# A change to a kernel

A Trainium2 kernel in Tile. Each change is traced through the code before it is run; then its result is given, and at the end why.

## The inputs

From the reference program:

~~~python
D_MODEL = 1024
BATCH = 1
SEQ = 256
DEPTH = 2
CHUNK = 64
Q_BLOCK = 128
P_DIM = 256
MLA_HEADS = 8
MLA_NOPE = 64
MLA_ROPE = 32
MLA_V = 64
Q_LORA = 256
KV_LORA = 256
ROPE_BASE = 10000.0
SB_HEADS = 8
SB_DIM = 64
FOX_HEADS = 16
FOX_DIM = 64
D_FF = ((-(-8 * D_MODEL // 3)) + 255) // 256 * 256
DEEPNORM_ALPHA = (2.0 * DEPTH) ** 0.25
DEEPNORM_BETA = (8.0 * DEPTH) ** -0.25
N_EVEN = (DEPTH + 1) // 2
N_ODD = DEPTH // 2
IN_A = Q_LORA + KV_LORA + MLA_ROPE
IN_B = 3 * SB_HEADS * SB_DIM
IN_C = 3 * FOX_HEADS * FOX_DIM + FOX_HEADS
MIX_A = MLA_HEADS * MLA_V + SB_HEADS * SB_DIM
MIX_C = FOX_HEADS * FOX_DIM
DEPTH_2 = 1
D_MIX = D_MODEL
RET_HEADS = 4
RET_DK = 128
RET_DV = 128
RET_CHUNK = 128
NSA_HEADS = 8
NSA_KV_GROUPS = 2
NSA_HPG = NSA_HEADS // NSA_KV_GROUPS
NSA_DH = 64
CMP_LEN = 32
CMP_STRIDE = 16
CMP_HID = 256
SEL_BLOCK = 64
SEL_TOPN = 16
WINDOW = 512
FORCED_SCORE = 1e9
ROPE_THETA = 10000.0
PEER_HEADS = 8
PEER_NKEYS = 128
PEER_TOPK = 16
PEER_DQ = 256
def setup_inputs(seed=0):
    out = dict(first_inputs(seed))
    for name, value in second_inputs(seed + 1).items():
        if name != "x":
            out[name + "_2"] = value
    return out
def setup_inputs(seed=0):
    import zlib
    import numpy as np
    out = dict(_drawn_inputs(seed))
    spreads = {}
    factors = {'a_q_norm': 8.0,
     'a_kv_norm': 8.0,
     'ple_b_gate': 8.0,
     'b_ada_2': 3.448,
     'g_norm_mix_2': 8.0,
     'pe_cmp_k_2': 8.0,
     'pe_cmp_v_2': 8.0,
     'w_cmp_k1_2': 3.569,
     'b_cmp_k1_2': 8.0,
     'w_cmp_k2_2': 3.546,
     'b_cmp_v1_2': 40.966,
     'g_norm_ffn_2': 7.647,
     'g_norm_final_2': 7.789}
    for name, (base, spread) in spreads.items():
        noise = np.random.default_rng([zlib.crc32(name.encode()), seed]).standard_normal(out[name].shape)
        drawn = base * np.exp(spread * noise) if base else spread * noise
        out[name] = __import__('jax').numpy.asarray(drawn.astype(out[name].dtype))
    for name, factor in factors.items():
        out[name] = (out[name] * factor).astype(out[name].dtype)
    return out
~~~

## The kernel

This version passes the check below. Parts that the changes do not touch are left out, as marked.

~~~python
import math
from contextlib import ExitStack
import numpy as np
# ... lines 4 to 13 stand in the diff
PSUM = bass.MemoryType.PSUM
# ... lines 15 to 20 stand in the diff
NF = DFF // 128
W2C = [4, 4, 4, 4, 4, 2]
A_GROUPS = [352, 352, 352]
C_GROUPS = [400, 384, 256]
M_GROUPS = [384, 408, 512, 512, 512, 512, 512]
VEC = {}
_n = 0
for _k, _w in (("ln1g0", 8), ("ln1b0", 8), ("ln2g0", 8), ("ln2b0", 8), ("ln1g1", 8), ("ln1b1", 8),
               ("ln2g1", 8), ("ln2b1", 8), ("qn", 2), ("kvn", 2), ("gmix", 8), ("gffn", 8),
               ("bada", 48), ("c", 8), ("pek", 16), ("pev", 16)):
    VEC[_k] = (_n, _w)
    _n += _w
NVEC = _n
ROWS = ["ln1g0", "ln1b0", "ln2g0", "ln2b0", "pleb0", "ln1g1", "ln1b1", "ln2g1", "ln2b1", "pleb1",
        "bga1", "bga2", "gfin", "misc"]
CON = {}
CON_W = {}
for _c, _items in (("conP", (("ident", 128), ("ones", 128), ("iota", 128))),
                   ("con0", (("chunk", 128), ("pastT", 128), ("past01", 128), ("negtri", 128), ("mlatab", 256),
# ... lines 40 to 48 left out
def constants():
    f = np.float32
    out = {c: np.zeros((128, n), f) for c, n in CON_W.items()}
    def put(k, a):
        c, o, w = CON[k]
        a = np.asarray(a, f)
        out[c][:a.shape[0], o:o + w] = a.reshape(a.shape[0], w)
    i = np.arange(128)
    put("ident", np.eye(128))
    put("ones", np.ones((128, 128)))
# ... lines 59 to 70 left out
    def tok(a):
        return a.reshape(2, 128, -1).transpose(1, 0, 2)
# ... lines 73 to 75 left out
    put("mlatab", np.concatenate([np.ones((64, 256)), c.T, c.T, -s.T, s.T], 0))
# ... lines 77 to 88 left out
    put("iota", np.broadcast_to(i, (128, 128)))
# ... lines 90 to 93 left out
    t = np.arange(256).reshape(2, 128).T
# ... lines 95 to 105 left out
def feat(w, per):
    K, N = w.shape
    kc, nf = K // 128, N // 128
    a = w.reshape(kc, 128, nf, 128).transpose(2, 1, 0, 3)
    return np.ascontiguousarray(
        a.reshape(nf // per, per, 128, kc, 128).transpose(0, 2, 1, 3, 4).reshape(nf // per, 128, per * kc * 128))
def tokm(w, kper):
    K, N = w.shape
    return np.ascontiguousarray(
        w.reshape(K // 128 // kper, kper, 128, N).transpose(0, 2, 1, 3).reshape(K // 128 // kper, 128, kper * N))
def swap_half(a, axis=-1):
    x, y = np.split(a, 2, axis=axis)
    return np.concatenate([y, x], axis=axis)
def prep(z):
# ... lines 120 to 123 left out
    o["x_tm"] = np.ascontiguousarray(x.reshape(2, 128, D).transpose(1, 0, 2).reshape(128, 2 * D))
    o["x_T"] = np.ascontiguousarray(x.T.reshape(8, 128, 256).transpose(1, 0, 2).reshape(128, 2048))
    o["p_T"] = np.ascontiguousarray(z["p"][:, 0].transpose(0, 2, 1).reshape(2, 2, 128, 256)
                                    .transpose(0, 2, 1, 3).reshape(2, 128, 512))
    w = z["a_w_in"][0]
    cq, ckv, kr, sb = np.split(w, [256, 512, 544], axis=1)
    sb = sb.reshape(D, 3, 512)
# ... lines 131 to 134 left out
    qk = np.stack([sb[:, 0].reshape(D, 4, 128), sb[:, 1].reshape(D, 4, 128)], 2).reshape(D, 1024)
    o["a_sb"] = feat(qk, 2)
    uq = z["a_w_uq"][0].reshape(256, 8, 96)
    uq = np.concatenate([uq, swap_half(uq[:, :, 64:])], 2).reshape(256, 1024)
    o["a_uq"] = feat(uq, 8)
    o["a_ukv"] = feat(z["a_w_ukv"][0], 8)
    w = z["a_w_out"][0].reshape(8, 128, D)[[0, 1, 2, 4, 5, 6, 3, 7]].reshape(D, D)
    o["a_out"] = np.concatenate([tokm(w[:, :512], 4), tokm(w[:, 512:], 4)], 0)
    w = z["c_w_in"][0]
    qkv, fl = w[:, :3072].reshape(D, 3, 1024), w[:, 3072:]
# ... lines 145 to 148 left out
    qk = np.stack([qkv[:, 0].reshape(D, 8, 128), qkv[:, 1].reshape(D, 8, 128)], 2).reshape(D, 2048)
    o["c_qk"] = feat(qk, 2)
    o["c_out"] = np.concatenate([tokm(z["c_w_out"][0][:, :512], 4), tokm(z["c_w_out"][0][:, 512:], 4)], 0)
    for l in range(2):
        w13 = np.stack([z["ffn_w1"][l].reshape(D, NF, 128), z["ffn_w3"][l].reshape(D, NF, 128)], 2).reshape(D, 2 * DFF)
        o[f"f13_{l}"] = feat(w13, 2)
        w2 = z["ffn_w2"][l]
        ch = np.zeros((2, 6, 128, 2048), np.float32)
        for h in range(2):
            k = 0
            for i, n in enumerate(W2C):
                ch[h, i, :, :n * 512] = tokm(w2[k * 128:(k + n) * 128, h * 512:(h + 1) * 512], n)[0]
                k += n
        o[f"f2_{l}"] = ch.reshape(12, 128, 2048)
        g = z["ple_w_gate"][l]
        o[f"pg_{l}"] = np.concatenate([tokm(g[:, :512], 4), tokm(g[:, 512:], 4)], 0)
        pp = z["ple_w_proj"][l]
        o[f"pp_{l}"] = np.concatenate([tokm(pp[:, :512], 2), tokm(pp[:, 512:], 2)], 0)
    o["ada"] = np.ascontiguousarray(z["w_ada_2"][0].reshape(4, 2, 128, 6, 1024).transpose(3, 0, 2, 1, 4).reshape(24, 128, 2048))
    w = z["w_in_2"][0]
    sp = np.split(w, np.cumsum([512, 512, 512, 512, 512, 128, 128, 128, 128, 128, 128]), axis=1)
    rq, rk, rv, rg, nq, kc, vc, ks, vs, kw, vw, gt = sp
    gt = gt.reshape(D, 8, 3)
    nq = np.stack([nq[:, :256].reshape(D, 4, 64), nq[:, 256:].reshape(D, 4, 64)], 2).reshape(D, 512)
    for i, a in enumerate([np.concatenate([kc, ks, kw], 1), np.concatenate([vc, vs, vw, gt.reshape(D, 24)], 1), nq, rq, rk, rv, rg]):
        o[f"m_g{i}"] = tokm(a, 4)
    for n in "kv":
        o[f"cw1{n}"] = np.ascontiguousarray(z[f"w_cmp_{n}1_2"][0].reshape(16, 128, 256).transpose(1, 0, 2).reshape(128, 4096))
        o[f"cw2{n}"] = np.ascontiguousarray(z[f"w_cmp_{n}2_2"][0].reshape(2, 128, 64).transpose(1, 0, 2).reshape(128, 128))
    w = z["w_out_2"][0]
    nsa = w[512:].reshape(2, 4, 64, D).transpose(1, 0, 2, 3).reshape(512, D)
    w = np.concatenate([nsa, w[:512]], 0)
    o["m_out"] = np.concatenate([tokm(w[:, :512], 4), tokm(w[:, 512:], 4)], 0)
    o["pq"] = feat(z["w_peer_q_2"][0], 2)
# ... lines 183 to 189 stand in the diff
        vec[:, off:off + w_] = a
    def col(a):
        return a.reshape(-1, 128).T
    for l in range(2):
        for nm in ("ln1", "ln2"):
            put(f"{nm}g{l}", col(z[f"{nm}_g"][l]))
            put(f"{nm}b{l}", col(z[f"{nm}_b"][l]))
    put("qn", col(z["a_q_norm"][0]))
    put("kvn", col(z["a_kv_norm"][0]))
    put("gmix", col(z["g_norm_mix_2"][0]))
    put("gffn", col(z["g_norm_ffn_2"][0]))
    put("bada", col(z["b_ada_2"][0]))
    put("c", col(z["c_2"][0]))
    put("pek", z["pe_cmp_k_2"][0].reshape(16, 2, 64).transpose(1, 2, 0).reshape(128, 16))
    put("pev", z["pe_cmp_v_2"][0].reshape(16, 2, 64).transpose(1, 2, 0).reshape(128, 16))
    o["vec"] = vec
    rows = np.zeros((len(ROWS), D), np.float32)
    for l in range(2):
        for nm in ("ln1", "ln2"):
# ... lines 209 to 211 left out
    b = z["b_ada_2"][0].reshape(6, D)
# ... lines 213 to 221 left out
def build(tc, nc, I, out, dbg=None):
    P = 128
    es = ExitStack()
    cp = es.enter_context(tc.tile_pool(name="cp", bufs=1))
    wp = es.enter_context(tc.tile_pool(name="wp", bufs=1))
    xp = es.enter_context(tc.tile_pool(name="xp", bufs=2))
    sp = es.enter_context(tc.tile_pool(name="sp", bufs=4))
    ps = es.enter_context(tc.tile_pool(name="ps", bufs=4, space=PSUM))
    dr = es.enter_context(tc.tile_pool(name="dr", bufs=1, space=DRAM))
    cnt = [0]
    def nm(s):
        cnt[0] += 1
        return f"{s}_{cnt[0]}"
    def acc():
        return ps.tile([P, 512], F32, tag="acc", name=nm("acc"))
    def mt():
        return ps.tile([P, 512], F32, tag="mt", name=nm("mt"))
    cons = {}
    def load_con(pool, k):
        cons[k] = pool.tile([P, CON_W[k]], F32, name=k)
        nc.sync.dma_start(cons[k], I[k])
    def C(k, rows=P):
        c, o, w = CON[k]
        return cons[c][:rows, o:o + w]
# ... lines 246 to 253 left out
    ga = cp.tile([P, 2, D], F32, name="ga")
    modT = cp.tile([P, 4, 8], F32, name="modT")
    def raw(src, n):
        r = wp.tile([P, 2048], F32, tag="wr", name=nm("wr"), bufs=4)
        nc.sync.dma_start(r[:, :n], src)
        return r
    def load(src, n, part, lo_eng=None, before=None, behind=None):
        if before is None:
            r = raw(src, n)
        else:
            r = wp.tile([P, 2048], F32, tag="wr", name=nm("wr"), bufs=4)
            for o in range(0, n, part):
                before(o // part)
                nc.sync.dma_start(r[:, o:o + part], src[:, o:o + part])
        parts = []
        for o in range(0, n, part):
            hi = wp.tile([P, 1024], F32R, tag="wh", name=nm("wh"), bufs=4)
            lo = wp.tile([P, 1024], F32R, tag="wl", name=nm("wl"), bufs=4)
            eng = dve if lo_eng is None else lo_eng[(o // part) % len(lo_eng)]
            i = act.copy(hi[:, :part], r[:, o:o + part])
            j = eng.tensor_sub(lo[:, :part], r[:, o:o + part], hi[:, :part].bitcast(F32))
            if behind:
                first = behind.pop(0) if isinstance(behind, list) else behind
                after(i, first[0])
                after(j, first[1])
            parts.append((hi[:, :part], lo[:, :part]))
        return parts
    def row(k, n=D):
        r = xp.tile([P, D], F32, tag="row", name=nm("row"), bufs=2)
        nc.sync.dma_start(r[:, :n], I["rows"][ROWS.index(k), :n].partition_broadcast(P))
        return r
    class Ordered:
        def __init__(self, eng, on):
            self.eng, self.on, self.last = eng, on, None
        def __getattr__(self, name):
            f = getattr(self.eng, name)
            def issue(*args, **kw):
                inst = f(*args, **kw)
                if self.on:
                    after(inst, self.last)
                self.last = inst
                return inst
            return issue
    pe, dve, act, pool_ = (Ordered(e, e is nc.tensor) for e in (nc.tensor, nc.vector, nc.scalar, nc.gpsimd))
# ... lines 298 to 302 left out
    def mm(o, l, r, start, stop):
        pe.matmul(o, l, r, start=start, stop=stop)
    def tr(o, i):
        pe.transpose(o, i, C("ident"))
    def mm3(o, lh, ll, rh, rl, first, last):
        mm(o, lh, rh, start=first, stop=False)
        mm(o, lh, rl, start=False, stop=False)
        mm(o, ll, rh, start=False, stop=last)
    def put_hl(h, l, src):
        act.copy(h, src)
        return dve.tensor_sub(l, src, h.bitcast(F32))
# ... lines 314 to 316 left out
    tp = es.enter_context(tc.tile_pool(name="tp", bufs=1))
    Z = {}
# ... lines 319 to 322 left out
    def tsl(tt):
        return slice(tt * 128, (tt + 1) * 128)
    def csl(half):
        return slice(half * 512, (half + 1) * 512)
    def TX(T):
        def f(k, tt):
            h, l = T[k // 2]
            return h[:, k % 2, tsl(tt)], l[:, k % 2, tsl(tt)]
        return f
    def token_major(T, srcs, widths_kc, n, cb, K=8, hook=None, tail=0, before=None, lo_eng=None, behind=None,
                    between=None):
        banks = [acc(), acc()]
        last = []
        k = 0
        for src, kc in zip(srcs, widths_kc):
            for h, l in load(src, kc * n, 2 * n, lo_eng, None if k else before, behind):
                for kk in range(2):
                    if hook and k in hook:
                        hook[k]()
                    s = slice(kk * n, (kk + 1) * n)
                    if k >= K - tail:
                        last.append((k, h[:, s], l[:, s]))
                    else:
                        for tt in range(2):
                            mm3(banks[tt][:, :n], *T(k, tt), h[:, s], l[:, s], k == 0, k == K - 1)
                    k += 1
        for tt in range(2):
            if tt and between:
                between()
            for k, h, l in last:
                mm3(banks[tt][:, :n], *T(k, tt), h, l, k == 0, k == K - 1)
            cb(tt, banks[tt])
    def group8(T, name, n, cb, hook=None, before=None, **how):
        token_major(TX(T), [I[name][0], I[name][1]], [4, 4], n, cb, hook=hook, before=before, **how)
    def feat_pair(T, src=None, bank=None, w=None, by_k=False, between=None):
        b = (bank or acc)()
        w = w or load(src, 2048, 1024)
        for a, k in [(a, k) for k in range(8) for a in range(2)] if by_k else [(a, k) for a in range(2) for k in range(8)]:
# ... lines 361 to 364 left out
            mm3(b[:, a * 256:(a + 1) * 256], h[:, tsl(k)], l[:, tsl(k)], xh[:, k % 2], xl[:, k % 2],
# ... lines 366 to 369 left out
        after(act.activation(r, var, AF.Sqrt, bias=eps, scale=scale), prev)
        dve.reciprocal(r, r)
        return r
    def transposed(src, g=None, b=None, between=None):
        T = T_tiles(range(4))
        ms = [mt().rearrange("p (k t) -> p k t", k=2) for _ in range(4)]
        for tt in range(2):
# ... lines 377 to 429 left out
    def layer_norm(r, grow, brow, between=None):
        parts = (slice(0, 384), slice(384, 768))
        rest = slice(768, D)
        for tt in range(2):
# ... lines 434 to 452 left out
        for half in range(2):
# ... lines 454 to 457 left out
    def new_x():
        return xp.tile([P, 2, D], F32, tag="x", name=nm("x"))
# ... lines 460 to 463 left out
    def logits(q, k, mask, rows=128):
        banks = [mt(), mt()]
        parts = ((0, 128), (128, 256))
# ... lines 467 to 494 left out
    def softmax_pair(q, k, scale, mask, gate=None, rows=128):
        banks = logits(q, k, mask, rows)
        pt = Z["ap"].tile([P, 2, 384], F32, tag="P", name=nm("P"), bufs=2)
# ... lines 498 to 587 left out
        (h, lo), (wh, wl) = ple["x"], ple["w"]
        for tt in range(2):
# ... lines 590 to 593 left out
    def ffn_ple(x, l, ada_ids, gb):
        with tc.tile_pool(name=f"ff{l}", bufs=1) as fp:
            gh = fp.tile([P, NF, 256], F32R, tag="gh", name=nm("gh"))
            gl = fp.tile([P, NF, 256], F32R, tag="gl", name=nm("gl"))
            pr = ple["out"] = fp.tile([P, 2, D], F32, tag="pr", name=nm("pr"))
# ... lines 599 to 654 left out
    xt0 = wp.tile([P, 2048], F32, tag="wr", name="xt0", bufs=4)
# ... lines 656 to 670 left out
    with tc.tile_pool(name="a0", bufs=1) as hp:
# ... lines 672 to 683 left out
        with tc.tile_pool(name="a0p", bufs=1) as pp0:
# ... lines 685 to 761 left out
        with tc.tile_pool(name="a0a", bufs=2) as ap:
# ... lines 763 to 838 left out
    with tc.tile_pool(name="a1", bufs=1) as hp:
# ... lines 840 to 921 left out
    def make(eng, first=None):
# ... lines 923 to 927 left out
        hi = wp.tile([P, 1024], F32R, tag="wh", name=nm("wh"), bufs=4)
        lo = wp.tile([P, 1024], F32R, tag="wl", name=nm("wl"), bufs=4)
# ... lines 930 to 935 left out
    with tc.tile_pool(name="a2", bufs=1) as hp:
# ... lines 937 to 944 left out
        def rope_tm(b, nh, d, cc, s_):
            A = hp.tile([P, 512], F32, tag="ropeA", name=nm("rA"), bufs=2)[:, :nh * d].rearrange("p (h d) -> p h d", h=nh)
# ... lines 947 to 958 left out
        sg = hp.tile([P, 2, 512], F32, name="sg")
        rqk = [hp.tile([P, 2, 512], F32, tag=f"rqk{i}", name=f"rqk{i}") for i in range(2)]
        rv = hp.tile([P, 2, 512], F32, name="rv")
        def cbm0(tt, b):
            A, Bt = rope_tm(b, 6, 64, ctab("nsac", tt), ctab("nsas", tt))
# ... lines 964 to 971 left out
        def cbm2(tt, b):
            A, Bt = rope_tm(b, 8, 64, ctab("nsac", tt), ctab("nsas", tt))
# ... lines 974 to 976 left out
        def cbrope(dst):
            def f(tt, b):
                A, Bt = rope_tm(b, 4, 128, ctab("retc", tt), ctab("rets", tt))
# ... lines 980 to 995 left out
        def blocks(n):
# ... lines 997 to 1005 left out
            for g in range(2):
                base = c2[:, g]
# ... lines 1008 to 1018 left out
        def hidden_sum(n):
            four = hp.tile([P, 256], F32, tag="hid4", name=nm("hid4"))
            act.copy(four, HID[n])
            b = mt()[:32, :256]
            mm(b, C("fold"), four, start=True, stop=True)
# ... lines 1024 to 1028 left out
        def compressed_T(n):
            hid = HID[n]
            hidT = hp.tile([P, 2, 128], F32, tag="hidT", name=nm("hidT"))
            m = mt()
            for a in range(2):
                pe.transpose(m[:, a * 32:(a + 1) * 32], hid[:, tsl(a)], C("ident")[:32, :32])
            for a in range(2):
                act.copy(hidT[:, a].rearrange("p (g j n) -> p g j n", g=2, j=4),
                               m[:, a * 32:(a + 1) * 32].rearrange("p (g n) -> p g n", g=2)[:, :, None, :].to_broadcast([P, 2, 4, 16]))
            HT[n] = hidT
        def compressed(n):
            hidT = HT[n]
            w2 = hp.tile([P, 2, 64], F32, tag="cw2", name=nm("cw2"))
            nc.sync.dma_start(w2.rearrange("p a n -> p (a n)"), I["cw2" + "kv"[n]])
            m = mt()
            if n == 0:
                for g in range(2):
                    for k in range(2):
                        mm(m[g * 64:(g + 1) * 64, :128], w2[:, k], hidT[:, k], start=(k == 0), stop=(k == 1))
                for j in range(4):
                    dve.tensor_mul(kcb[:, j], m[:, :128], C("cblk")[:, tsl(j)])
            else:
                for k in range(2):
                    mm(m[:, :64], hidT[:, k], w2[:, k], start=(k == 0), stop=(k == 1))
                for j in range(4):
                    for g in range(2):
                        dve.tensor_scalar(vcb[:, j, g * 64:(g + 1) * 64], m[:, :64],
                                                C("csel")[:, 4 * g + j:4 * g + j + 1], None, op0=ALU.mult)
        gv = gate.rearrange("p t (g j c) -> p t g j c", g=2, c=3)
        CS = {}
        def cmp_logits(tt):
            m = mt()[:, :128]
            for j in range(4):
                mm(m, nqT[:, j, tsl(tt)], kcb[:, j], start=(j == 0), stop=(j == 3))
            s = hp.tile([P, 8, 16], F32, tag="cs", name=nm("cs"), bufs=2)
            dve.tensor_add(s, m.rearrange("p (h n) -> p h n", h=8),
                                 C("cmask")[:, None, tt * 16:(tt + 1) * 16].to_broadcast([P, 8, 16]))
            mx = sp.tile([P, 8], F32, tag="cmx", name=nm("cmx"))
            dve.reduce_max(mx, s, axis=AX.X)
            dve.tensor_scalar(mx, mx, -1e20, None, op0=ALU.max)
            dve.tensor_sub(s, s, mx[:, :, None].to_broadcast([P, 8, 16]))
            act.activation(s, s, AF.Exp, scale=0.125)
            sm = sp.tile([P, 8], F32, tag="csm", name=nm("csm"))
            dve.reduce_sum(sm, s, axis=AX.X)
# ... lines 1073 to 1076 left out
            dve.tensor_mul(s, s, sm[:, :, None].to_broadcast([P, 8, 16]))
            CS[tt] = s
        def cmp_T():
            m = mt()
            for tt in range(2):
                tr(m[:, tsl(tt)], CS[tt].rearrange("p h n -> p (h n)"))
            act.copy(pcT, m[:, :256])
# ... lines 1084 to 1089 left out
        def nsa_pv(u, PT):
            j, br = divmod(u, 2)
            if br == 0:
                OB[j] = acc()[:, :256]
            pv(OB[j], PT, lambda kb, a: vsw[:, kb, br, a * 64:(a + 1) * 64], start=br == 0, stop=False)
            if br == 1:
                mm(OB[j], vcb[:, j], pcT, start=False, stop=True)
                finish_pair(oT, j, OB.pop(j))
        rT = []
        y = None
        py = []
        def ret_T(i):
            rT.append(hp.tile([P, 4, 256], F32, tag=f"m4{'ab'[i]}", name=nm("rT")))
            for j2 in range(2):
                tr4(rT[i][:, 2 * j2:2 * j2 + 2].rearrange("p a t -> p (a t)"),
                    [rqk[i][:, tt, tsl(2 * j2 + a)] for a in range(2) for tt in range(2)])
        RS = {}
        def ret_scores(h_):
            m = mt()
            mm(m[:, 0:256], rT[1][:, h_, :128], rT[0][:, h_], start=True, stop=True)
            mm(m[:, 256:384], rT[1][:, h_, 128:], rT[0][:, h_, 128:], start=True, stop=True)
            if h_ == 2:
                RS["t"] = xp.tile([P, 2, 512], F32, tag="row", name=nm("RS"), bufs=2)
            t = RS["t"][:, h_ - 2] if h_ >= 2 else hp.tile([P, 512], F32, tag=("c2", "blk")[h_], name=nm("RS"))
            dm = C("dmat")[:, h_ * 256:(h_ + 1) * 256]
# ... lines 1115 to 1117 left out
        def ret_pv(h_):
            s, t = tsl(h_), RS.pop(h_)
            mm(py[0][:, s], t[:, 0:128], rv[:, 0, s], start=True, stop=True)
            mm(py[1][:, s], t[:, 128:256], rv[:, 0, s], start=True, stop=False)
            mm(py[1][:, s], t[:, 256:384], rv[:, 1, s], start=False, stop=True)
        def ret_norm():
            y = hp.tile([P, 2, 512], F32, tag="rqk0", name="y")
            for tt in range(2):
                st = sp.tile([P, 4, 6], F32, tag="rst", name=nm("rst"), bufs=2)
                mv = sp.tile([P, 4, 2], F32, tag="rmv", name=nm("rmv"), bufs=2)
                for h_ in range(4):
                    dve.bn_stats(st[:, h_], py[tt][:, tsl(h_)])
                    dve.bn_aggr(mv[:, h_], st[:, h_])
                rs = rstd_of(mv[:, :, 1], eps6, 1.0, [P, 4])
                for h_ in range(4):
                    dve.tensor_scalar(y[:, tt, tsl(h_)], py[tt][:, tsl(h_)], mv[:, h_, 0:1], rs[:, h_:h_ + 1],
                                            op0=ALU.subtract, op1=ALU.mult)
                dve.tensor_mul(y[:, tt], y[:, tt], sg[:, tt])
            return y
        def ret_out(y):
            oT.update(T_tiles((2, 3)))
            for j2 in range(2):
                m = mt()
                for a in range(2):
                    for tt in range(2):
                        tr(m[:, tsl(2 * a + tt)], y[:, tt, tsl(2 * j2 + a)])
                put_hl(*oT[2 + j2], m.rearrange("p (a t) -> p a t", a=2))
# ... lines 1145 to 1152 left out
        for j2 in range(2):
            tr4(nqT[:, 2 * j2:2 * j2 + 2].rearrange("p a t -> p (a t)"),
                [nqr[:, tt, tsl(2 * j2 + a)] for a in range(2) for tt in range(2)])
# ... lines 1156 to 1160 left out
        def step(u, extra=None):
            def f():
                PT = transposeP(PS.pop(u))
# ... lines 1164 to 1169 left out
        def first():
            compressed(1)
            PT = transposeP(PS.pop(0))
# ... lines 1173 to 1176 left out
        group8(T, "m_g3", 512, cbrope(rqk[0]), hook={1: lambda: (compressed(0), compressed_T(1)), 2: first, 6: step(1, cmp_T)})
# ... lines 1178 to 1182 left out
        py += [acc(), acc()]
        for h_ in range(4):
            ret_pv(h_)
        y = ret_norm()
        step(7)()
        xm = new_x()
        act_set(3)
        def cbo(tt, half, b):
            t = hp.tile([P, 512], F32, tag="ropeA", name=nm("mo"), bufs=2)
            mark["b", tt] = dve.tensor_mul(t, b, ga[:, 0, csl(half)])
            mark["x", tt] = dve.tensor_add(xm[:, tt, csl(half)], t, x[:, tt, csl(half)])
            square_sum(xm, tt, half)
            if half:
                mark["n", tt], _ = rms_rows(xm, x, tt)
        halves(oT, "m_out", cbo, hook={4: lambda: ret_out(y)})
    dump("x4", xm)
    for first in (mark["x", 0], mark["n", 0]):
        make(dve, first)
    T = transposed(x, am[:, 1], modT[:, 2], between=lambda: ada_sum(5, last_ada[0]))
    ada_adds(T["last"])
# ... lines 1203 to 1208 stand in the diff
    def block():
        return pp.tile([P, 512], F32, tag="A", name=nm("A"), bufs=NA)
    def keep():
        return spare.pop(0) if spare else block()
    def feed(eng, lag):
        while order and freed and freed[0] <= now[0] - lag:
            freed.pop(0)
            make(eng)
    def down_steps():
        e, b = nxt[0], acc()
        nxt[0] += 1
        A = store[e] = keep()
        for a in range(2):
            h, l = made.pop(0)
            for k in range(8):
                xh, xl = T[k // 2]
                mm3(b[:, a * 256:(a + 1) * 256], h[:, tsl(k)], l[:, tsl(k)], xh[:, k % 2], xl[:, k % 2], k == 0, k == 7)
                if k == 7:
                    freed.append(now[0])
                    if a:
                        act.activation(A, b, AF.Gelu_apprx_tanh)
                yield
    run = [None, 0]
    def fill(n, eng, lag):
        now[0] += 1
        feed(eng, lag)
        for _ in range(n):
            if run[1] == 0:
                if nxt[0] == NST:
# ... lines 1238 to 1241 left out
    def more_down():
        e, w = nxt[0], load(I["dn"][nxt[0]], 2048, 1024)
        nxt[0] += 1
        A = store[e] = block()
        act.activation(A, feat_pair(T, bank=mt, w=w), AF.Gelu_apprx_tanh)
    Gd = dr.tile([16, P, P, 16], F32, name="Gd")
    dve.on = True
    with tc.tile_pool(name="rp", bufs=1) as rp:
        sk = [block() for _ in range(4)]
        for i, s in enumerate(sk):
            nc.sync.dma_start(s, I["sk"][:, csl(i)])
        idx = rp.tile([P, 2, 16, 8, 4], BF, name="idxf")
        vals = block().rearrange("p (a h s k) -> p a h s k", a=2, h=8, s=2)
        tv = rp.tile([P, 8, 16], F32, name="tv")
        tj = rp.tile([P, 8, 16], U32, name="tj")
        iu = block().bitcast(U32).rearrange("p (a h s k) -> p a h s k", a=2, h=8, s=2)
        slotw = rp.tile([P, P], F32, name="slotw")
        slotb = rp.tile([P, 2, P, 4], BF, name="slotb")
        slotp = rp.tile([P, P, 3, 4], BF, name="slotp")
        iota1 = rp.tile([P, P], BF, name="iota1")
        iota4 = rp.tile([P, 16, 4], BF, name="iota4")
        oh2 = xp.tile([P, 2, 16, 128], BF, tag="x", name="oh2")
        cand = xp.tile([P, 8, 112], F32, tag="row", name="cand", bufs=2)
        L2 = xp.tile([P, 2, 8, P], BF, tag="row", name="L2", bufs=2)
# ... lines 1266 to 1276 left out
        def query(c, w):
            q = block()
            act.copy(q, feat_pair(T, w=w, by_k=c == 0))
            return q.rearrange("p (a t) -> p a t", a=2)
        def scores(c, q):
            m = mt()
            for tt in range(2):
                for p_ in range(2):
                    mm(m[:, tsl(tt * 2 + p_)], q[:, p_, tsl(tt)], sk[c // 2][:, tsl(2 * (c % 2) + p_)], start=True, stop=True)
            S = block()
            act.copy(S, m)
# ... lines 1288 to 1290 left out
        def pair_rows(tt, c, n=1):
            v, o = vals[:, tt, c:c + n], cand[:, c:c + n]
            dve.tensor_add(o[:, :, 0:64].rearrange("p h (a b) -> p h a b", a=4),
                           v[:, :, 0, 0:4, None].to_broadcast([P, n, 4, 16]),
                           v[:, :, 1, None, :].to_broadcast([P, n, 4, 16]))
            dve.tensor_add(o[:, :, 64:112].rearrange("p h (a b) -> p h a b", a=12),
                           v[:, :, 0, 4:16, None].to_broadcast([P, n, 12, 4]),
                           v[:, :, 1, None, 0:4].to_broadcast([P, n, 12, 4]))
            return [(cand[:, i], tv[:, i], tj[:, i]) for i in range(c, c + n)]
        def slots(tt):
            for p_ in range(2):
                act.copy(idx[:, p_], iu[:, tt, :, p_].rearrange("p h r -> p r h")[:, :, :, None].to_broadcast([P, 16, 8, 4]))
            ev = block()[:, 0:384].rearrange("p (a h k) -> p a h k", a=3, h=8)
            w = ev[:, 2]
            fill(8, dve, 1)
            dve.tensor_sub(w, tv, tv[:, :, 0:1].to_broadcast([P, 8, 16]))
            act.activation(w, w, AF.Exp)
            ab_ = block().bitcast(U32).rearrange("p (a n) -> p a n", a=4)
            abf = rp.tile([P, 5, 128], BF, tag="abf", name=nm("abf"))
            j = tj.rearrange("p h k -> p (h k)")
            for i, (n, op) in enumerate(((4, ALU.logical_shift_right), (2, ALU.logical_shift_right),
# ... lines 1312 to 1318 left out
            dve.tensor_mul(abf[:, 1::2], abf[:, 1::2], far[:, None, :].to_broadcast([P, 2, 128]))
# ... lines 1320 to 1322 left out
            for p_ in range(2):
                oh = oh2[:, p_]
                dve.tensor_tensor(oh.rearrange("p r (a b) -> p r a b", b=4),
                                  abf[:, 2 * p_].rearrange("p (a b) -> p a b", b=4)[:, None].to_broadcast([P, 16, 32, 4]),
                                  iota4[:, :, None, :].to_broadcast([P, 16, 32, 4]), op=ALU.is_equal)
                oh4 = oh.rearrange("p r (h k d) -> p (r h) k d", h=8, d=4)
                dve.tensor_mul(oh4, oh4, idx[:, p_].rearrange("p r h d -> p (r h) d")[:, :, None].to_broadcast([P, 128, 4, 4]))
                ohs.append(oh)
                fill(9, dve, 1)
            sm = sp.tile([P, 8], F32, tag="psm", name=nm("psm"))
            dve.reduce_sum(sm, w, axis=AX.X)
            dve.reciprocal(sm, sm)
            dve.tensor_mul(w, w, sm[:, :, None].to_broadcast([P, 8, 16]))
# ... lines 1336 to 1339 left out
            for p_, oh in enumerate(ohs):
                dve.tensor_add(ev[:, p_].rearrange("p h k -> p (h k)"), oh[:, 0], oh[:, 1])
            return ev
        def slots_T(tt, ev):
            m = mt()
            for i in range(3):
                tr(m[:, tsl(i)], ev[:, i].rearrange("p h k -> p (h k)"))
            act.copy(slotw, m[:, 256:384])
            act.copy(slotb, m[:, :256].rearrange("p (a t) -> p a t", a=2)[:, :, :, None].to_broadcast([P, 2, P, 4]))
            four = [P, P, 4]
            rest = ev[:, 0].rearrange("p h k -> p (h k)")
            dve.tensor_copy(slotp[:, :, 0], slotw[:, :, None].to_broadcast(four))
            dve.tensor_sub(rest, slotw, slotp[:, :, 0, 0])
            dve.tensor_copy(slotp[:, :, 1], rest[:, :, None].to_broadcast(four))
            dve.tensor_sub(slotp[:, :, 2], rest[:, :, None].to_broadcast(four), slotp[:, :, 1])
        def gen_chunk(ch):
            stg = rp.tile([P, P, 16], F32, tag="stg", name=nm("stg"), bufs=2)
            for q8 in range(2):
                t = (ch % 8) * 16 + q8 * 8
                L = L2[:, q8]
                R = rp.tile([P, 8, P], BF, tag="R", name=nm("R"), bufs=2)
                for i, o in ((0, L), (1, R)):
                    dve.tensor_tensor(o.rearrange("p t (n d) -> p t n d", d=4),
                                      iota1.rearrange("p (n d) -> p n d", d=4)[:, None].to_broadcast([P, 8, 32, 4]),
                                      slotb[:, i, t:t + 8][:, :, None, :].to_broadcast([P, 8, 32, 4]), op=ALU.is_equal)
                for q4 in range(2):
                    q = slice(4 * q4, 4 * q4 + 4)
                    Lw = rp.tile([P, 4, 3, P], BF, tag="Lw", name=nm("Lw"), bufs=2)
                    dve.tensor_mul(Lw.rearrange("p t j (n d) -> p t j n d", d=4),
                                   L[:, q].rearrange("p t (n d) -> p t n d", d=4)[:, :, None].to_broadcast([P, 4, 3, 32, 4]),
                                   slotp[:, t + 4 * q4:t + 4 * q4 + 4][:, :, :, None, :].to_broadcast([P, 4, 3, 32, 4]))
                    m = mt()
# ... lines 1372 to 1377 stand in the diff
            nc.sync.dma_start(Gd[ch], stg)
            if ch >= 14:
                act.copy(Gl[:, ch - 14], stg[:, 0:8])
        for _ in range(2):
            make(dve, T["last"])
        qs, Ss = {}, {}
        for c in range(8):
            qs[c] = query(c, [made.pop(0), made.pop(0)])
            freed.extend([now[0]] * 2)
            if c == 0:
                dve.tensor_copy(iota1, C("iota"))
                dve.tensor_copy(iota4, C("iota")[:, 0:16, None].to_broadcast([P, 16, 4]))
            else:
                Ss[c - 1] = scores(c - 1, qs.pop(c - 1))
            feed(pool_, 0)
            if c:
                top16(key_rows(c - 1, Ss.pop(c - 1)) + (pair_rows(0, c - 2) if c > 1 else []))
        fill(16, pool_, 0)
        S7 = scores(7, qs.pop(7))
        fill(16, pool_, 0)
        top16(key_rows(7, S7) + pair_rows(0, 6))
        fill(16, pool_, 0)
        for tt in range(2):
            if tt == 0:
                top16(pair_rows(0, 7))
            else:
# ... lines 1404 to 1416 stand in the diff
                    Gl = sp.tile([P, 2, 256], F32, tag="tT", name="Gl", bufs=2)[:, 0].rearrange("p (c e t) -> p c e t", c=2, e=8)
                gen_chunk(8 * tt + ch)
# ... lines 1419 to 1463 stand in the diff
            square_sum(xf, tt, half)
        ss = sp.tile([P, 1], F32, tag="ss", name=nm("ss"))
        dve.tensor_add(ss, sqs[:, tt, 0:1], sqs[:, tt, 1:2])
        rs = rstd_of(ss, eps6, 1.0 / D, [P, 1])
        for half in range(2):
            s = csl(half)
            dve.tensor_mul(xg[:, tt, s], xf[:, tt, s], gfin[:, s])
            if half:
                act.activation(xg[:, tt, s], xg[:, tt, s], AF.Copy, scale=rs)
            else:
                dve.tensor_scalar(xg[:, tt, s], xg[:, tt, s], rs, None, op0=ALU.mult)
            (nc.scalar if half else nc.sync).dma_start(out[tt, :, s], xg[:, tt, s])
    es.close()
def kernel(**inputs):
    import concourse.bacc as _bacc
    from concourse.bass_utils import run_bass_kernel_spmd as _run
    arrays = prep(inputs)
    nc = _bacc.Bacc("TRN2", target_bir_lowering=False, num_devices=1)
    ins = {k: nc.dram_tensor(k, v.shape, mybir.dt.from_np(v.dtype), kind="ExternalInput").ap() for k, v in arrays.items()}
    out = nc.dram_tensor("out_dram", (2, 128, D), F32, kind="ExternalOutput").ap()
# ... lines 1484 to 1486 left out
    return r.results[0]["out_dram"].reshape(1, 256, D)
~~~

## The check

Each version is built for the chip and then run in the instruction-level simulator with its race detector on. The run must end, and the outputs must be finite and agree with the reference within bounds. A version can fail by a data race, a semaphore race, a deadlock, NaN or inf, wrong values, a read of memory that it has not written, or a refusal by the build. The simulator fills memory that was never written with NaN and refuses most reads of bytes that still belong to an earlier tile. Tile gives a tile its slot at its first write; tiles of one tag take their slots in the order in which the code first writes them, while other ready work may be reordered; a deadlock over slots is found when the kernel is built. The race detector takes semaphore waits and drains, with what follows from them, as order. Queue order serves between TensorE's matmuls and transposes, except in the row-tile case below; on another engine it does not order a compute instruction's write after an earlier compute instruction's read, whatever the distance. It also counts as data races, when nothing orders them, two engines on one PSUM bank and 32-partition quadrant, reads included; two matmuls from different row tiles of one tiling mode into one bank and quadrant; and two Pool instructions in which different Q7 cores both read or both write the same 16 partitions, the cores being counted from each operand's start partition. A wait on an engine's compute instruction covers its earlier compute instructions. Most reads of SBUF or PSUM bytes last written under another tensor's name are refused, padding included.

## Change 1, to the kernel above

~~~diff
--- before.py
+++ after.py
@@ -4,10 +4,12 @@
 import concourse.bass as bass
 import concourse.tile as tile
 from concourse import mybir
+from concourse.ap import dram_disjoint_views
 F32 = mybir.dt.float32
 F32R = mybir.dt.float32r
 BF = mybir.dt.bfloat16
 U32 = mybir.dt.uint32
+I32 = mybir.dt.int32
 AF = mybir.ActivationFunctionType
 ALU = mybir.AluOpType
 AX = mybir.AxisListType
@@ -15,6 +17,9 @@
 DRAM = bass.MemoryType.DRAM
 NEG = -1e30
 TAIL = 8
+NS = 16
+NJ = 128 - 2 * NS
+T0, T1, T2 = 61, 20, 83
 ROOT2 = 4.0 ** 0.25
 D = 1024
 DFF = 2816
@@ -183,7 +188,7 @@
     o["sk"] = np.ascontiguousarray(z["peer_subkeys_2"][0].reshape(16, 128, 128).transpose(2, 0, 1).reshape(128, 2048))
     dn = z["peer_down_2"][0].reshape(64, 2, 128, 8, 128).transpose(0, 4, 1, 3, 2)
     o["dn"] = np.ascontiguousarray(dn.reshape(64, 128, 2048))
-    o["up"] = np.ascontiguousarray(z["peer_up_2"][0].reshape(64, 2, 128, 1024).transpose(0, 2, 1, 3).reshape(64, 128, 2048))
+    o["up"] = np.ascontiguousarray(z["peer_up_2"][0])
     vec = np.zeros((128, NVEC), np.float32)
     def put(k, a):
         off, w_ = VEC[k]
@@ -1203,6 +1208,7 @@
     x = xm
     pp = es.enter_context(tc.tile_pool(name="pp", bufs=1))
     NE, NA = 64, 24
+    cnt_b = []
     store = {}
     nxt = [0]
     spare = []
@@ -1372,6 +1378,9 @@
                     for i in range(4):
                         for j in range(3):
                             mm(m[:, tsl(i)], R[:, 4 * q4 + i], Lw[:, i, j], start=j == 0, stop=j == 2)
+                        n = t + 4 * q4 + i
+                        mm(cnt_b[0][:, ch // 8 * NJ:(ch // 8 + 1) * NJ], R[:, 4 * q4 + i], L[:, 4 * q4 + i, 2 * NS:],
+                           start=n == 0, stop=n == 127)
                     o = 8 * q8 + 4 * q4
                     act.copy(stg[:, :, o:o + 4], m.rearrange("p (t e) -> p e t", t=4))
                     fill(4 if q4 else 3, dve, 2)
@@ -1404,13 +1413,16 @@
                 for h in range(0, 8, 2):
                     top16(pair_rows(1, h, 2))
                     fill(10, dve, 1)
-                spare.extend(xp.tile([P, 2, 512], F32, tag="row", name="Arow", bufs=2)[:, i] for i in range(2))
+                Ar = xp.tile([P, 2, 512], F32, tag="row", name="Arow", bufs=2)
+                spare.extend(Ar[:, i] for i in range(2))
             ev = slots(tt)
             if tt:
                 Ax = xp.tile([P, 4, 512], F32, tag="x", name="Ax")
                 spare.extend(Ax[:, i] for i in range(4))
             fill(14, dve, 1)
             slots_T(tt, ev)
+            if tt == 0:
+                cnt_b.append(acc())
             fill(10, dve, 1)
             for ch in range(8):
                 if tt and ch == 6:
@@ -1419,45 +1431,205 @@
         while nxt[0] < NST or run[1]:
             fill(1, dve, 0)
     dve.on = False
-    dve.on = False
-    for _ in range(2):
+    more_down()
+    mp_ = es.enter_context(tc.tile_pool(name="mp", bufs=2))
+    W = 264
+    Pd = nc.dram_tensor("Pd", (NJ * P, W), F32, kind="Internal").ap()
+    Pv = dram_disjoint_views(Pd, NJ)
+    wk = xp.tile([P, 1024], F32, tag="row", name="wk", bufs=2)
+    M = wk[:, 0:192].bitcast(BF).rearrange("p (c j) -> p c j", c=4)
+    totb = wk[:NJ, 192:448].bitcast(BF).rearrange("p (c t) -> p c t", c=4)
+    pr = wk[:, 448:832]
+    posi = wk[:, 832:928].bitcast(U32)
+    u2 = wk[:, 928:1024].bitcast(BF).rearrange("p (b j) -> p b j", b=2)
+    few = wk[:, 928:936]
+    tri = mp_.tile([P, P], BF, tag="tri", name="tri", bufs=1)
+    oneb = mp_.tile([P, P], BF, tag="oneb", name="oneb", bufs=1)
+    pool_.iota(wk[:, 832:833].bitcast(I32), pattern=[[0, 1]], base=0, channel_multiplier=1)
+    act.copy(oneb, C("ones"))
+    dve.tensor_copy(wk[:, 833:834], wk[:, 832:833].bitcast(I32))
+    dve.tensor_scalar(tri, C("iota"), wk[:, 833:834], None, op0=ALU.is_gt)
+    dve.tensor_scalar(wk[:, 928:1024].bitcast(BF), cnt_b[0][:, 0:2 * NJ], 0.5, None, op0=ALU.is_gt)
+    dve.tensor_mul(M[:, 1], u2[:, 0], u2[:, 1])
+    dve.tensor_sub(M[:, 0:3:2], u2, M[:, 1, None, :].to_broadcast([P, 2, NJ]))
+    dve.tensor_sub(M[:, 3], oneb[:, :NJ], u2[:, 0])
+    dve.tensor_sub(M[:, 3], M[:, 3], M[:, 2])
+    b = mt()
+    for c in range(4):
+        mm(b[:NJ, tsl(c)], M[:, c], oneb, start=c == 0, stop=c == 3)
+    act.copy(wk[:NJ, 192:448].bitcast(BF), b[:NJ])
+    more_down()
+    b = mt()
+    mm(b[:, :4 * NJ], tri, wk[:, 0:192].bitcast(BF), start=True, stop=False)
+    for c in range(4):
+        o = b[:, c * NJ:(c + 1) * NJ]
+        mm(o, totb[:, c], tri[:NJ, :NJ], start=False, stop=False)
+        for c_ in range(c):
+            mm(o, totb[:, c_], oneb[:NJ, :NJ], start=False, stop=False)
+        mm(b[:, 4 * NJ + c:4 * NJ + c + 1], totb[:, c], oneb[:NJ, 0:1], start=False, stop=c == 3)
+    dve.tensor_mul(pr, wk[:, 0:192].bitcast(BF), b[:, :4 * NJ])
+    dve.tensor_add(pr[:, 0:2 * NJ], pr[:, 0:2 * NJ], pr[:, 2 * NJ:4 * NJ])
+    dve.tensor_add(posi, pr[:, 0:NJ], pr[:, NJ:2 * NJ])
+    dve.tensor_copy(few[:, 0:4], b[:, 4 * NJ:4 * NJ + 4])
+    dve.tensor_add(few[:, 1:2], few[:, 1:2], few[:, 0:1])
+    dve.tensor_add(few[:, 2:3], few[:, 2:3], few[:, 1:2])
+    for i, (n, op) in enumerate(((T1, ALU.is_lt), (T0, ALU.is_gt), (T2, ALU.is_gt))):
+        dve.tensor_scalar(few[:, i:i + 1], few[:, i:i + 1], 128.0 * n, None, op0=op)
+    dve.tensor_add(few[:, 0:1], few[:, 0:1], few[:, 1:2])
+    flag = few[:, 4:5].bitcast(I32)
+    dve.tensor_add(flag, few[:, 0:1], few[:, 2:3])
+    upb = [[acc(), acc()], [acc(), acc()]]
+    class Gates:
+        tiles = {}
+        def __call__(self, e):
+            g = e // 4
+            if g not in self.tiles:
+                G = mp_.tile([P, 16, 8, 16], F32, tag="sg", name=nm("G"), bufs=2)
+                c0 = 16 if g else 14
+                nc.sync.dma_start(G[:, :c0], Gd[:c0, :, 8 * g:8 * g + 8, :].rearrange("c p e t -> p c e t"))
+                self.tiles[g] = G
+            return self.tiles[g]
+    gates = Gates()
+    def weigh(e):
+        G, A = gates(e), store[e]
+        if e < NS:
+            for a in range(2):
+                for c in ((slice(0, 16),) if e >= 4 else (slice(0, 14), slice(14, 16))):
+                    o = A[:, a * 256:(a + 1) * 256].rearrange("p (c t) -> p c t", c=16)[:, c]
+                    dve.tensor_mul(o, o, Gl[:, :, (2 * e + a) % 8] if c.start else G[:, c, (2 * e + a) % 8])
+            return
+        pt = mp_.tile([P, 2, W + 8], F32, tag="pt", name=nm("pt"), bufs=5)
+        for a in range(2):
+            i = 2 * e + a
+            pool_.iota(pt[:, a, 128:136].bitcast(I32), pattern=[[0, 8]], base=i * P, channel_multiplier=1)
+            o = pt[:, a].rearrange("p (b w) -> p b w", b=2)[:, :, 0:128].rearrange("p b (c t) -> p b c t", c=8)
+            dve.tensor_mul(o, A[:, a * 256:(a + 1) * 256].rearrange("p (b c t) -> p b c t", b=2, c=8),
+                           G[:, :, i % 8].rearrange("p (b c) t -> p b c t", b=2))
+        for a in range(2):
+            j = 2 * (e - NS) + a
+            nc.gpsimd.indirect_dma_start(Pv[j], bass.IndirectOffsetOnAxis(ap=posi[:, j:j + 1], axis=0), pt[:, a, 0:W], None)
+        store.pop(e)
+    def hl_pair():
+        return (mp_.tile([P, 2, 256], F32R, tag="ph", name=nm("ph")),
+                mp_.tile([P, 2, 256], F32R, tag="pl", name=nm("pl")))
+    def parts(r, used=(0, 1)):
+        ws = {}
+        for a in used:
+            h = wp.tile([P, 1024], F32R, tag="wh", name=nm("wh"), bufs=4)
+            l = wp.tile([P, 1024], F32R, tag="wl", name=nm("wl"), bufs=4)
+            put_hl(h, l, r[:, a * 1024:(a + 1) * 1024])
+            ws[a] = (h, l)
+        return ws
+    def up(banks, ph, pl, u, a, tt, half, first, last):
+        mm3(banks[tt][half], ph[:, a, tsl(tt)], pl[:, a, tsl(tt)], u[a][0][:, csl(half)], u[a][1][:, csl(half)],
+            first, last)
+    def static_parts(e):
+        ph, pl = hl_pair()
+        put_hl(ph, pl, store.pop(e).rearrange("p (a t) -> p a t", a=2))
+        r = wp.tile([P, 2048], F32, tag="wr", name=nm("wr"), bufs=4)
+        nc.sync.dma_start(r.rearrange("p (a d) -> p a d", a=2),
+                          I["up"][2 * e * P:(2 * e + 2) * P].rearrange("(a p) d -> p a d", a=2))
+        return ph, pl, parts(r)
+    def static_up(e):
+        ph, pl, u = static_parts(e)
+        for a in range(2):
+            for tt in range(2):
+                for half in range(2):
+                    up(upb, ph, pl, u, a, tt, half, e == 0 and a == 0, False)
+    def row_parts(i, used):
+        tts = set(used[0]) | set(used[1])
+        tiles = [a for a in range(2) if used[a]]
+        o, n = (0, W) if len(tts) == 2 else (128 * min(tts), 136)
+        Pc = mp_.tile([P, 2, W + 8], F32, tag="pt", name=nm("Pc"), bufs=5)
+        a0, a1 = tiles[0], tiles[-1] + 1
+        nc.sync.dma_start(Pc[:, a0:a1, o:o + n],
+                          Pd[(2 * i + a0) * P:(2 * i + a1) * P, o:o + n].rearrange("(a p) w -> p a w", p=P))
+        r = wp.tile([P, 2048], F32, tag="wr", name=nm("wr"), bufs=4)
+        for a in tiles:
+            nc.gpsimd.indirect_dma_start(r[:, a * 1024:(a + 1) * 1024], None, I["up"],
+                                         bass.IndirectOffsetOnAxis(ap=Pc[:, a, 128:129].bitcast(U32), axis=0))
+        ph, pl = hl_pair()
+        b0, b1 = min(tts), max(tts) + 1
+        v = Pc.rearrange("p a (b w) -> p a b w", b=2)[:, a0:a1, b0:b1, 0:128]
+        put_hl(*(x.rearrange("p a (b t) -> p a b t", b=2)[:, a0:a1, b0:b1] for x in (ph, pl)), v)
+        return ph, pl, parts(r, tiles)
+    def row_up(i, used):
+        ph, pl, u = row_parts(i, used)
+        for a in range(2):
+            for tt in used[a]:
+                for half in range(2):
+                    up(upb, ph, pl, u, a, tt, half, False, False)
+    work = []
+    for g in (0, 4, 5, 6, 1, 7, 8, 2, 9, 3, 10, 11, 12, 13, 14, 15):
+        work.extend(range(4 * g, 4 * g + 4))
+    def weigh_some(n):
+        while work and n and work[0] < max(nxt[0] - 1, NS):
+            weigh(work.pop(0))
+            n -= 1
+    su = 0
+    weigh_some(5)
+    while nxt[0] < NE:
+        if (nxt[0] - 30) % 4 == 0:
+            static_up(su)
+            su += 1
         more_down()
-    mp_ = es.enter_context(tc.tile_pool(name="mp", bufs=2))
-    upb = [[acc(), acc()], [acc(), acc()]]
-    G = None
+        weigh_some(2)
+    nxt[0] += 1
+    weigh_some(len(work))
+    def blocks_of(j):
+        return [tt for tt, t in ((0, j < T0), (1, T1 <= j < T2)) if t]
+    order_ = [(i, (blocks_of(2 * i), blocks_of(2 * i + 1))) for i in range(NJ // 2)]
+    two = [x for x in order_ if len(x[1][0]) + len(x[1][1]) == 4]
+    one = [x for x in order_ if 0 < len(x[1][0]) + len(x[1][1]) < 4]
+    one = [x for xs in zip(one[:len(one) // 2], one[len(one) // 2:]) for x in xs] + one[2 * (len(one) // 2):]
+    seq = []
+    while two or one:
+        if two:
+            seq.append(two.pop(0))
+        if one:
+            seq.append(one.pop(0))
+    rest = list(range(su, NS - 1))
+    lead = 3
+    for _ in range(lead):
+        static_up(rest.pop(0))
+    gap = len(seq) // (len(rest) + 1)
+    for n, q in enumerate(seq):
+        row_up(*q)
+        if rest and n % gap == gap - 1:
+            static_up(rest.pop(0))
+    while rest:
+        static_up(rest.pop(0))
+    e = NS - 1
+    ph, pl, u = static_parts(e)
+    v = nc.values_load(flag[0:1, 0:1])
+    engines = (pe, dve, act, pool_)
+    for eng in engines:
+        eng.last = None
+    with tc.If(v > 0, preferred_fallthrough_block=False):
+        more = [[mt(), mt()], [mt(), mt()]]
+        out_of = [(i, [[tt for tt in range(2) if tt not in blocks_of(2 * i + a)] for a in range(2)]) for i in range(NJ // 2)]
+        out_of = [(i, used) for i, used in out_of if used[0] or used[1]]
+        todo = [[(i, a) for i, used in out_of for a in range(2) if tt in used[a]] for tt in range(2)]
+        for i, used in out_of:
+            ph_, pl_, u_ = row_parts(i, used)
+            for a in range(2):
+                for tt in used[a]:
+                    for half in range(2):
+                        up(more, ph_, pl_, u_, a, tt, half, (i, a) == todo[tt][0], (i, a) == todo[tt][-1])
+        for tt in range(2):
+            for half in range(2):
+                t = block()
+                dve.tensor_mul(t, more[tt][half], ga[:, 1, csl(half)])
+                dve.tensor_add(x[:, tt, csl(half)], x[:, tt, csl(half)], t)
+    for eng in engines:
+        eng.last = None
     gfin = row("gfin")
-    def up(e, ph, pl, u, a, tt, half):
-        mm3(upb[tt][half], ph[:, a, tsl(tt)], pl[:, a, tsl(tt)], u[a][0][:, csl(half)], u[a][1][:, csl(half)],
-            e == 0 and a == 0, e == NE - 1 and a == 1)
-    for e in range(NE):
-        if e % 4 == 0:
-            G = mp_.tile([P, 16, 8, 16], F32, tag="sg", name=nm("G"), bufs=3)
-            c0 = 16 if e else 14
-            nc.sync.dma_start(G[:, :c0], Gd[:c0, :, 2 * e:2 * e + 8, :].rearrange("c p e t -> p c e t"))
-        if nxt[0] < NE and nxt[0] <= e + 1:
-            more_down()
-        A = store.pop(e)
-        pt = mp_.tile([P, 2, 256], F32, tag="pt", name=nm("pt"))
-        for a in range(2):
-            for c in ((slice(0, 16),) if e >= 4 else (slice(0, 14), slice(14, 16))):
-                dve.tensor_mul(pt[:, a].rearrange("p (c t) -> p c t", c=16)[:, c],
-                               A[:, a * 256:(a + 1) * 256].rearrange("p (c t) -> p c t", c=16)[:, c],
-                               Gl[:, :, (2 * e + a) % 8] if c.start else G[:, c, (2 * e + a) % 8])
-        ph = mp_.tile([P, 2, 256], F32R, tag="ph", name=nm("ph"))
-        pl = mp_.tile([P, 2, 256], F32R, tag="pl", name=nm("pl"))
-        put_hl(ph, pl, pt)
-        u = load(I["up"][e], 2048, 1024)
-        if e < NE - 1:
-            for a in range(2):
-                for tt in range(2):
-                    for half in range(2):
-                        up(e, ph, pl, u, a, tt, half)
     act_set(3)
     xf, xg = new_x(), new_x()
     for tt in range(2):
         for half in range(2):
             for a in range(2):
-                up(e, ph, pl, u, a, tt, half)
+                up(upb, ph, pl, u, a, tt, half, False, a == 1)
             s = csl(half)
             dve.tensor_mul(xf[:, tt, s], upb[tt][half], ga[:, 1, s])
             dve.tensor_add(xf[:, tt, s], xf[:, tt, s], x[:, tt, s])
~~~

### Trace

1. The hunks in order.
- Imports: `dram_disjoint_views`, `I32`. Constants `NS = 16`, `NJ = 96`, `T0, T1, T2 = 61, 20, 83`.
- `prep`: `o["up"]` keeps its natural row layout.
- `cnt_b = []`.
- `gen_chunk`: one more matmul per token into `cnt_b[0]`, columns `ch // 8 * NJ` onward, from `R` and `L[..., 32:]`.
- `Arow`: one tile of tag "row" in place of two.
- `cnt_b.append(acc())` at `tt == 0`.
- Tail: one `more_down()`, DRAM tensor `Pd` [12288, 264], tile `wk` (tag "row") with views `M`, `totb`, `pr`, `posi`, `u2`, `few`; `tri`, `oneb`; two `mt` banks; `weigh` with a scatter, `row_parts` with a gather; tags "sg" (bufs 2), "pt" (bufs 5), "ph", "pl"; a `tc.If` fallback on four `mt` banks.

2. `cnt_b` groups. Can two groups in one bank collide? `n = t + 4*q4 + i` with `t = (ch % 8)*16 + q8*8` runs 0..127 over `ch` 0..7 into columns 0:96. It runs 0..127 again over `ch` 8..15 into columns 96:192. The second `start` comes after the first group's last matmul. The Trainium skill, "PSUM — Partial Sum Buffer", states that such a start clears bits and leaves data, so columns 0:96 survive. `m` comes from tag "mt", another live tile and so another bank.

3. "acc" slots, 4 in all. `cnt_b[0]` holds one from chunk 0 until the `is_gt` read, leaving three for `down_steps`. The four `upb` banks are first written in `static_up(0)`. `tt=1, half=1` may need the slot of `cnt_b[0]`. Its release needs only the `is_gt` read, which precedes it in the code and depends on nothing later. `more_down` uses `bank=mt`, so no cycle forms here.

4. The masks in `wk`, in fp32 columns. `M` is 0:192 (384 bf16 = 4 x 96). `totb` is 192:448 (512 bf16), `pr` 448:832, `posi` 832:928, `u2` 928:1024 (192 bf16). The iota writes column 832 and `tensor_copy` writes 833; `tri` reads 833 before `posi` overwrites it, all under the name `wk`. `M[:, 1] = u0*u1`, `M[:, 0] = u0 - M1`, `M[:, 2] = u1 - M1`, `M[:, 3] = 1 - u0 - M2`. The four classes partition each expert row. `few` overlays `u2` only after the last `u2` read, and Tile tracks that on the one tile.

5. Totals and positions. The first `b` gets four matmuls on partitions 0:96 with disjoint 128-column ranges and `start=c == 0`. Later ones find clear bits and overwrite. Counts are at most 128, exact in bf16. The second `b` starts with `tri` over 128 partitions and columns 0:384. `tri[k, m] = (m > k)` gives the count in lower partitions. `totb[:, c]` against `tri[:NJ, :NJ]` adds earlier columns of class c, and `oneb` adds whole earlier classes. Columns 384..387 have clear bits and are overwritten with class totals. `posi` is thus a permutation of 0..12287, below 2^24 and exact in fp32, and every row of `Pd` is written once.

6. Flag. After the two adds, `few[0]`, `few[1]`, `few[2]` hold cumulative ends of classes 0, 1, 2. The tests are `few0 < 2560`, `few1 > 7808`, `few2 > 10624`. These match `blocks_of`: block 0 for tiles below 61, block 1 for tiles 20..82. Columns 0:5 of `few` are written before they are read.

7. Scatter layout. `pt[:, a]` has 272 columns seen as 2 x 136. The multiply writes 0:128 and 136:264, the iota 128:136. `pt[:, a, 0:W]` is therefore fully written. Indices `posi[:, j]` are unique within one DMA. The iota value `i*128 + p` with `i = 2e + a` is the row of `I["up"]`, the same row `static_parts` loads for small e. For e = 16, `j = 0, 1`; for e = 63, `j = 94, 95`, the last view.

8. `row_parts` by hand. i = 0: block 0 only, `o, n = 0, 136`, index column 128 loaded. i = 10: both blocks, 0:264. i = 30: tile 60 uses both and tile 61 block 1 only, full width loaded. i = 31: `o = 128`, columns 128:264, index included, and `v` covers 136:264. i = 41: tile 82 only, `a0, a1 = 0, 1`; `r[:, 0:1024]` is gathered and `parts` reads only that. i = 42..47 are dropped. `seq` has 20 + 22 = 42 entries.

9. Static count. The value of `NST` is left out, so `su` cannot be counted. With `nxt` entering near 30, `su` ends at 9 (30, 34, ..., 62), `rest` is 9..14, three go as lead, and `gap = 42 // 4 = 10`. In any case e = 0..14 each run once and e = 15 closes the groups with `a == 1`. In-place weighing of group 3 is tenth in `work`; with 5 + 2 per trip it has consumed 40 entries after about 18 trips, while `static_up(12)` comes after the loop. Group 1 ends at entry 20, after about 8 trips; `static_up(4)` comes at trip 16. Group 2 ends at entry 32, before trip 32. Each static block is weighed first.

10. Space in `mp`, bytes per partition. Old: "sg" 3 x 8192, "pt" 2 x 2048, "ph" and "pl" 4 x 2048, total 36864. New: "sg" 16384, "pt" 5 x 2176 = 10880, "ph" and "pl" 8192, `tri` and `oneb` 512, total 35968, which is smaller.

11. Tag "row", bufs 2. `Ar` holds one slot until its two blocks are consumed, `wk` the other until the flag is loaded. `gfin` is requested after the `If` and needs only those releases. Which experts sit in `Ar` follows from lines left out.

12. Tiles across the `If`. `ph, pl, u = static_parts(e)` are written before the block and read after it. In the order of the code they would hold one of two "ph"/"pl" slots and two of four "wh"/"wl" slots. Inside, each `row_parts` takes one "ph"/"pl" and at most two "wh"/"wl", released by its own matmuls. The four `more` banks fit the four free "mt" slots.

13. `Pd` ordering. The scatters write through `Pv[j]`; `row_parts` reads `Pd` itself. The Trainium skill, "DMA: Bandwidth & Descriptors", warns that a DMA reading another's output must wait on its completion semaphore. The views free scatters from each other, which is sound since their rows differ. The reads name the parent tensor after `weigh_some(len(work))` in program order, so a read-after-write edge on `Pd` is expected; the body of `dram_disjoint_views` is not printed.

14. Weighing. No certain fault was found in flags, indices, slots or space. The riskiest new access is the read of `Pd` after the scatters, closed by `weigh_some(len(work))` standing before the first `row_up` and by the permutation in `posi`. A race there, or a slot deadlock at the `If` of step 12, remains possible. The forecast is a pass.

Verdict before the run: it passes the check (chance of passing: 62 in 100).

### Result

The version passed the check. It also gave the right result on a Trainium2 chip.

## Why change 1 passed

A near version read memory that it had not written, or went out of bounds:

~~~text
RuntimeError: Attempt to read data for sbuf tensor pt_1974_13076 (id: 1599) accessed memory that's potentially conflicting with
  - stg_1926_12611 (line 1362, 
~~~

From that version to this one:

~~~diff
--- before.py
+++ after.py
@@ -1434,5 +1434,5 @@
     more_down()
     mp_ = es.enter_context(tc.tile_pool(name="mp", bufs=2))
-    W = 272
+    W = 264
     Pd = nc.dram_tensor("Pd", (NJ * P, W), F32, kind="Internal").ap()
     Pv = dram_disjoint_views(Pd, NJ)
@@ -1499,5 +1499,5 @@
                     dve.tensor_mul(o, o, Gl[:, :, (2 * e + a) % 8] if c.start else G[:, c, (2 * e + a) % 8])
             return
-        pt = mp_.tile([P, 2, W], F32, tag="pt", name=nm("pt"), bufs=5)
+        pt = mp_.tile([P, 2, W + 8], F32, tag="pt", name=nm("pt"), bufs=5)
         for a in range(2):
             i = 2 * e + a
@@ -1508,5 +1508,5 @@
         for a in range(2):
             j = 2 * (e - NS) + a
-            nc.gpsimd.indirect_dma_start(Pv[j], bass.IndirectOffsetOnAxis(ap=posi[:, j:j + 1], axis=0), pt[:, a], None)
+            nc.gpsimd.indirect_dma_start(Pv[j], bass.IndirectOffsetOnAxis(ap=posi[:, j:j + 1], axis=0), pt[:, a, 0:W], None)
         store.pop(e)
     def hl_pair():
@@ -1540,6 +1540,6 @@
         tts = set(used[0]) | set(used[1])
         tiles = [a for a in range(2) if used[a]]
-        o, n = (0, W) if len(tts) == 2 else (136 * min(tts) - 8 * min(tts), 136)
-        Pc = mp_.tile([P, 2, W], F32, tag="pt", name=nm("Pc"), bufs=5)
+        o, n = (0, W) if len(tts) == 2 else (128 * min(tts), 136)
+        Pc = mp_.tile([P, 2, W + 8], F32, tag="pt", name=nm("Pc"), bufs=5)
         a0, a1 = tiles[0], tiles[-1] + 1
         nc.sync.dma_start(Pc[:, a0:a1, o:o + n],
~~~

The most fragile place is the scatter in `weigh`, because its source tile has a gap. `pt[:, a]` is 272 columns wide so that it can be viewed as `(b w)` with `b=2`, 136 columns each. The multiply writes columns 0:128 and 136:264, and the iota writes `pt[:, a, 128:136]`. No instruction writes columns 264:272.

The line that keeps this right is the scatter's source `pt[:, a, 0:W]` with `W = 264`, which ends at the last written column. The tile keeps its shape through `W + 8`.

The near version had `W = 272` and sent `pt[:, a]` whole, so it read those 8 columns. The deciding rule comes from the check: most reads of bytes last written under another tensor's name are refused, padding included. The message names a read of `pt_1974_13076` in conflict with `stg_1926_12611`, a staging tile of the closed pool `rp`. The part shown does not name the instruction, but the scatter is the only read of a tile named `pt`, so it is the reader.

On a chip those stale columns would likely have been copied to `Pd` and `Pc` and left unused, since `v` and the index column do not cover them (not run).

The trace in hindsight. Step 7 decided it: the writes cover exactly 0:264 and the scatter reads `0:W`.

Step 1 is one short: it lists one `more_down()` in the tail, but the diff has a second one between the two `mt` banks, before the loop; no conclusion rests on that count.

Step 9 rested on a guess, "`nxt` entering near 30", as `NST` is left out; its trip counts stay unverified. Step 11 rested on left-out lines, and step 13 on the unprinted `dram_disjoint_views`.

The pass settles both doubts of step 14 for the check: no race was reported on the read of `Pd` after the scatters, and the build found no slot deadlock at the `If` of step 12. Step 14 ranked the `Pd` ordering as riskiest, whereas the near version failed on the scatter's source width. Whether the `tc.If` body ran is not shown.

To carry over. When a tile is padded so that a rearranged view divides evenly and a DMA then sends its rows out, list the columns that each writer covers and check that the DMA's source slice ends at the last written column.
